# A change to a kernel

A Trainium2 kernel in raw Bass. Each change is traced through the code before it is run; then its result is given, and at the end why.

## The inputs

From the reference program:

~~~python
D_MODEL = 1024
BATCH = 1
SEQ = 256
DEPTH = 1
DEC_BATCH = 1
DEC_SEQ = 512
PAST_LEN = 128
GRID_W = 64
N_Q_HEADS = 8
N_KV_HEADS = 2
HEAD_DIM = 64
ATTN_W = N_Q_HEADS * HEAD_DIM
KV_W = N_KV_HEADS * HEAD_DIM
ROPE_THETA = 10000.0
Q_BLOCK = 128
SSD_HEADS = 8
SSD_HEAD_DIM = 64
D_INNER = SSD_HEADS * SSD_HEAD_DIM
SSD_GROUPS = 2
D_STATE = 128
D_CONV = 5
CHUNK = 128
CONV_CH = D_INNER + 2 * SSD_GROUPS * D_STATE
MIX_W = ATTN_W + D_INNER
_K0 = ATTN_W
_V0 = _K0 + KV_W
_Z0 = _V0 + KV_W
_XBC0 = _Z0 + D_INNER
_DT0 = _XBC0 + CONV_CH
IN_COLS = _DT0 + 2 * SSD_HEADS
N_EXPERTS = 16
CAPACITY_FACTOR = 2
D_EXPERT = 1024
PLE_DIM = 256
DN_ALPHA = (2.0 * DEPTH) ** 0.25
DN_BETA = (8.0 * DEPTH) ** -0.25
NORM_EPS = 1e-6
LN_EPS = 1e-5
kernel_name = "hymba_gqa_ssd_expert_choice_encoder"
~~~

The reference program's inputs, by name, type and shape:

~~~text
x_prompt: float32 [1, 256, 1024]
x_sample: float32 [1, 512, 1024]
p_prompt: float32 [1, 1, 256, 256]
p_sample: float32 [1, 1, 512, 256]
ln_in_g: float32 [1024]
ln_in_b: float32 [1024]
w_in: float32 [1, 1024, 2320]
q_norm_w: float32 [1, 64]
k_norm_w: float32 [1, 64]
conv_w: float32 [1, 5, 1024]
conv_b: float32 [1, 1024]
dt_bias: float32 [1, 2, 8]
a_log: float32 [1, 2, 8]
d_skip: float32 [1, 8]
ssd_norm_w: float32 [1, 512]
w_out: float32 [1, 1024, 1024]
ln1_g: float32 [1, 1024]
ln1_b: float32 [1, 1024]
w_router: float32 [1, 1024, 16]
w_e_gate: float32 [1, 16, 1024, 1024]
w_e_up: float32 [1, 16, 1024, 1024]
w_e_down: float32 [1, 16, 1024, 1024]
w_ple_gate: float32 [1, 1024, 1024]
b_ple_gate: float32 [1, 1024]
w_ple: float32 [1, 256, 1024]
ln2_g: float32 [1, 1024]
ln2_b: float32 [1, 1024]
~~~

## The kernel

This version passes the check below. Parts that the changes do not touch are left out, as marked.

~~~python
from contextlib import ExitStack
import numpy as np
import concourse.bass as bass
from concourse import mybir
ALU = mybir.AluOpType
ACT = mybir.ActivationFunctionType
F32 = mybir.dt.float32
F32R = mybir.dt.float32r
BF16 = mybir.dt.bfloat16
U32 = mybir.dt.uint32
I32 = mybir.dt.int32
X = mybir.AxisListType.X
P = 128
D = 1024
KD = D // P
HD = 64
NQ, NKV = 8, 2
NH = 8
GROUPS, HPG = 2, 4
NSTATE = 128
TAPS = 5
CONV = 1024
KC = CONV // P
NE = 16
PLE = 256
GRID_W = 64
THETA = 10000.0
NORM_EPS, LN_EPS = 1e-6, 1e-5
ALPHA = 2.0 ** 0.25
K0, V0, Z0, XBC0, DT0, IN_COLS = 512, 640, 768, 1280, 2304, 2320
NB = 6
NEG = -1e30
def shape_constants(lengths):
    i = np.arange(P)
    ident = np.eye(P)
    upto = (i[:, None] <= i[None, :]) * 1.0
    onward = (i[:, None] >= i[None, :]) * 1.0
    mask_f = np.where(upto > 0, 0.0, NEG)
    mask_b = np.where(onward > 0, 0.0, NEG)
    inv = THETA ** (-np.arange(HD // 4) / (HD // 4))
    cs = []
    for n in lengths:
        pos = np.stack([np.arange(n) // GRID_W, np.arange(n) % GRID_W], -1)
        ang = (pos[:, :, None] * inv).reshape(n // P, P, HD // 2)
        cs.append(np.stack([np.cos(ang), np.sin(ang)], 2))
    cs = np.concatenate(cs).transpose(1, 0, 2, 3).reshape(P, -1)
    return np.concatenate([ident, upto, onward, mask_f, mask_b, cs], 1).astype(np.float32)
def hymba_layer(nc, A, consts, out_prompt, out_sample):
    TP = A["x_prompt"].shape[1] // P
    TS = A["x_sample"].shape[1] // P
    NT = TP + TS
    T = NT * P
    SEQS = [(0, TP), (TP, TS)]
    CAPP, CAPS = TP * P * 2 // NE, TS * P * 2 // NE
    CAP = CAPP + CAPS
    PADW = TP * P + TS * P + 6
    CW = PADW - 4
    def conv_col(t):
        return t * P if t < TP else t * P + 2
    ctx = ExitStack()
    with ctx:
        def sb(name, shape, dt=F32):
            return ctx.enter_context(nc.sbuf_tensor(name, shape, dt))
        def sem(name):
            return ctx.enter_context(nc.semaphore(name))
        at = {}
        def sb_at(name, shape):
            t = sb(name, shape)
            at[name] = nc.sbuf_base - 4 * int(np.prod(shape[1:]))
            return t
        def over(name, base, skip, shape):
            return nc.alloc_sbuf_tensor_at(name, shape, F32R, offset=at[base] + 4 * skip).ap()
        ring = sb_at("ring", [P, 3, KD * 512])
        late = sb_at("late", [P, KC * (PADW + CW)])
        xa = sb_at("xa", [P, NT, D])
        xT = sb_at("xT", [P, KD, T])
        mix = sb_at("mix", [P, NT, D])
        kvd = sb("kvd", [P, NT, 272])
        cst = sb("cst", [P, 5 * P + NT * 64])
        gb_in = sb_at("gb_in", [P, 2, D])
        gB, bB = sb("gB", [P, D]), sb("bB", [P, D])
        ssdw = sb("ssdw", [P, 512])
        qkw = sb("qkw", [P, 2, HD])
        hpar = sb("hpar", [P, 3, 16])
        maskb = sb("maskb", [P, 2, P], BF16)
        identb = sb("identb", [P, P], BF16)
        ones = sb("ones", [P, P])
        wr = sb("wr", [P, KD, NE])
        cw = sb("cw", [P, KC, TAPS + 1])
        stats = sb("stats", [P, 2, 12])
        mv = sb("mv", [P, NT, 2])
        sd = sb("sd", [P, 2, NT])
        qks = sb("qks", [P, 2, 3, 10])
        dtw = sb("dtw", [P, 9, NT * 16])
        att = sb("att", [P, 3, NT * NQ])
        gss = sb("gss", [P, 3, NT * GROUPS])
        rt = sb("rt", [P, 1, NT * NE])
        rs6 = sb("rs6", [P, 3, NT])
        topv = sb("topv", [NE, CAP])
        topi = sb("topi", [NE, CAP], U32)
        gateT = sb("gateT", [CAP, NE])
        idxT = sb("idxT", [CAP, NE], I32)
        idx_now = sb("idx_now", [CAP, 2], I32)
        qksq = sb("qksq", [P, 640])
        ps = ctx.enter_context(nc.psum_tensor("ps", [P, 8, 512], F32))
        x1_rows = nc.dram_tensor("x1_rows", (T, D), F32, kind="Internal").ap()
        acc_rows = nc.dram_tensor("acc_rows", (T, D), F32, kind="Internal").ap()
        ident = cst[:, 0:P]
        topf = cst[0:NE, 3 * P:3 * P + CAP]
        upto, onward = cst[:, P:2 * P], cst[:, 2 * P:3 * P]
        masks = cst[:, 3 * P:5 * P]
        rope = cst[:, 5 * P:].rearrange("p (t c a f) -> p t c a f", t=NT, c=2, a=2)
        u_pad = late[:, 0:KC * PADW].rearrange("p (m c) -> p m c", m=KC)
        conv = late[:, KC * PADW:].rearrange("p (m c) -> p m c", m=KC)
        cw_rows = late[0:TAPS + 1, KC * PADW + 6 * CW:KC * PADW + 6 * CW + CONV]
        xtok = late[:, 0:NT * 512].rearrange("p (t c) -> p t c", t=NT)
        btok = late[:, NT * 512:NT * 768].rearrange("p (t c) -> p t c", t=NT)
        slot = [ring[:, j, :] for j in range(3)] + [late[:, j * 4096:(j + 1) * 4096] for j in range(3)]
# ... lines 119 to 124 left out
        NPREV = sum(n - 1 for _, n in SEQS)
        state = s0[:, 0:4 * NPREV * 256].rearrange("p (d g n c) -> p d g n c", d=2, g=2, n=NPREV)
        prob = s1[:, 0:2048].rearrange("p (b c) -> p b c", b=4)
        dec = s1[:, 2048:3072].rearrange("p (d h l) -> p d h l", d=2, h=HPG)
        msum = s1[:, 3072:3584].rearrange("p (h l) -> p h l", h=HPG)
        offm = s1[:, 3584:4096].rearrange("p (d c) -> p d c", d=2)
        xrows = late[:, KC * PADW:KC * PADW + 4 * CW]
        tri_r = over("tri_r", "late", NT * 768, [P, 2, P])
        a_r = [over(f"a_r{i}", "late", NT * 768 + 2 * P + i * NT * 16, [P, NT, 16]) for i in range(2)]
        probT = [xrows[:, 0:2048].rearrange("p (b c) -> p b c", b=4),
                 gb_in[:, :, :].rearrange("p a c -> p (a c)").rearrange("p (b c) -> p b c", b=4)]
        cbT = xrows[:, 2048:2176]
        yadd = xrows[:, 2176:2432]
        ysum = xrows[:, 2432:2688]
        ysq = xrows[:, 2688:2944]
        xsc = qksq[:, 0:512].rearrange("p (d c) -> p d c", d=2)
        rot = gb_in[:, 0, 0:512].rearrange("p (b c) -> p b c", b=2)
        mixf = mix[:, :, :].rearrange("p t c -> p (t c)")
        sig = mixf[:, 4 * D:5 * D].rearrange("p (b c) -> p b c", b=2)
        logitsT = gB[0:NE, 0:T]
        affw = [gB[0:NE, 0:T], bB[0:NE, 0:T]]
# ... lines 146 to 156 left out
        CH = 2 * D
        raw = [late[:, j * CH:(j + 1) * CH] for j in range(NB)]
        where = [("ring", 4), ("ring", 8), ("xT", 0), ("xT", 4), ("ring", 0), ("mix", 0)]
        high = [over(f"high{j}", b, o * D, [P, CH]) for j, (b, o) in enumerate(where)]
        where[3] = ("gb_in", -2)
# ... lines 162 to 172 left out
        s_prep = sem("s_prep")
# ... lines 174 to 193 left out
        s_cums = sem("s_cums")
# ... lines 195 to 209 left out
        s_edec = sem("s_edec")
# ... lines 211 to 214 left out
        s_cbs = sem("s_cbs")
# ... lines 216 to 273 left out
        COLS = {"q": (0, K0), "kv": (K0, 256), "z": (0, 512)}
        tr_units = [(s_xT, t + 1) for t in range(NT)] + [(s_cw, 1)] \
            + [(s_xB, t + 1) for t in range(NT)] + [(s_qkT, t + 1) for t in range(NT)]
        U_XB, U_QK = NT + 1, 2 * NT + 1
        att_units = [(t, 4 * i + j) for t in range(NT) for i in range(NKV) for j in range(4)]
        NU = len(att_units)
        NG = NU // 4
# ... lines 281 to 283 left out
        EARLY = 8
# ... lines 285 to 296 left out
        QC = D // (2 * P)
        FIRST, PER = 2 * QC, 3 * QC
        def buf(i):
            return i % NB
        def buf0(n):
            return (n + NB - FIRST % NB) % NB
        def seq(e, i):
            return PER * e + (FIRST - PER + i)
        def landed(e, i):
            before = [buf0(n) for n in range(FIRST)].count(buf(i))
            return 16 * (PER // NB) * (e - 1) + 16 * (before + 1 + i // NB)
        DT, ANEG, ACUM, NACUM, EA, WDEC, CD, W1, W2 = range(9)
        def d16(r):
            return dtw[:, r, :].rearrange("p (t c) -> p t c", t=NT)
        block = ctx.enter_context(nc.Block())
        class Chain:
            def __init__(self, eng, s):
                self.eng, self.s, self.n = eng, s, 0
            def step(self, ins):
                self.n += 1
                ins.then_inc(self.s, 1)
            def settle(self):
                self.eng.wait_ge(self.s, self.n)
            def link(self, ins):
                self.step(ins)
                self.settle()
        @block.sync
        def _(sp):
# ... lines 325 to 327 left out
            def xtile(name, i):
                return A[name][0][i * P:(i + 1) * P, :]
            def bc(ap):
                return ap.partition_broadcast(P)
            def load_x(t):
                src = xtile("x_prompt", t) if t < TP else xtile("x_sample", t - TP)
                sp.dma_start(xa[:, t, :], src).then_inc(s_xin[t], 16)
            load_x(0)
            sp.dma_start(cst[:, 0:P], consts[:, 0:P]).then_inc(s_const, 16)
            sp.dma_start(gA, bc(A["ln_in_g"])).then_inc(s_const, 16)
            sp.dma_start(bA, bc(A["ln_in_b"])).then_inc(s_const, 16)
# ... lines 339 to 343 left out
            sp.dma_start(wkv[:, :, 256:272],
                         win[:, :, DT0:IN_COLS]).then_inc(s_slot[1], 16)
            sp.dma_start(cst[:, P:], consts[:, P:]).then_inc(s_tab, 16)
            for t in range(3, NT):
                load_x(t)
# ... lines 349 to 364 left out
            def load_wout(j, h):
                c = slice(h * 512, (h + 1) * 512)
                for i in range(2):
                    rows = A["w_out"][0][i * 256:(i + 1) * 256, c].rearrange("(k p) c -> p k c", p=HD)
                    sp.dma_start(slotk[j][i * HD:(i + 1) * HD, 0:4, :], rows).then_inc(s_slot[j], 16)
                sp.dma_start(slotk[j][:, 4:8, :], wout[:, 4:8, c]).then_inc(s_slot[j], 16)
# ... lines 371 to 384 left out
            def load(j, w, e, q):
                sp.dma_start(raw[j].rearrange("p (k c) -> p k c", k=2),
                             w[e, :, 2 * q:2 * q + 2, :]).then_inc(s_raw[j], 16)
# ... lines 388 to 418 left out
            for s in s_acc:
                sp.wait_ge(s, 16 * NT)
        @block.gpsimd
        def _(pool):
            ch = Chain(pool, s_pool)
            nc.gpsimd.memset(ones[:], 1.0)
            for c0, w in ((0, 2), (2 + TP * P, 2), (4 + T, 2)):
                nc.gpsimd.memset(u_pad[:, :, c0:c0 + w], 0.0)
            pool.wait_ge(s_const, 16 * 3)
            pool.wait_ge(s_tab, 16)
            nc.gpsimd.tensor_copy(maskb[:], masks.rearrange("p (d l) -> p d l", d=2))
            nc.gpsimd.tensor_copy(identb[:], ident).then_inc(s_prep, 1)
            pool.wait_ge(s_xa, NT)
            for t in range(NT):
                pool.wait_ge(s_rr, t + 1)
                for src, h0, n, w in ((mix[:, t, 0:512], 0, NQ, 0), (kvd[:, t, 0:P], NQ, NKV, 1)):
                    v = src.rearrange("p (h c) -> p h c", c=HD)
                    rs = qks[:, t % 2, 2, h0:h0 + n].unsqueeze(2).broadcast_to([P, n, HD])
                    ch.link(nc.gpsimd.tensor_tensor(v, v, rs, ALU.mult))
                    wb = qkw[:, w, :].unsqueeze(1).broadcast_to([P, n, HD])
# ... lines 439 to 452 left out
                pool.wait_ge(s_rope, t + 1)
            pool.wait_ge(s_cums, 2)
            pool.wait_ge(s_xB, NT)
            for n, (d, t, g, i, first) in enumerate(upd):
# ... lines 457 to 463 left out
            pool.wait_ge(s_proj, len(groups))
            nc.gpsimd.memset(kz, 0.0).then_inc(s_kz, 1)
            def heads(ap):
                return ap.rearrange("p (h c) -> p h c", h=HPG)
            def normalise(u):
                L = seq_of[att_units[u][0]][1] * P
                pool.wait_ge(s_rc, u + 1)
                nc.gpsimd.tensor_scalar(prob[:, u % 4, 0:L], prob[:, u % 4, 0:L], att[:, 2, u:u + 1], None,
                                        ALU.mult).then_inc(s_pn, 1)
            def ssd_sums(n):
                t, g = ssd_units[n]
                pool.wait_ge(s_tfb, n + 1)
                if n:
                    pool.wait_ge(s_y, n)
                nc.gpsimd.tensor_tensor(msum, dec[:, 0], dec[:, 1], ALU.add).then_inc(s_m, 1)
                if n:
                    pool.wait_ge(s_yo, n)
# ... lines 481 to 489 left out
            def gate(n):
                t, g = ssd_units[n]
                pool.wait_ge(s_yo, n + 1)
                z = mix[:, t, 512 + g * 256:512 + (g + 1) * 256]
                nc.gpsimd.tensor_tensor(z, ysum, z, ALU.mult).then_inc(s_yz, 1)
            pool.wait_ge(s_param, 16 * 11)
            for i in range(NU + 1):
# ... lines 497 to 505 left out
            def gather():
                pool.indirect_dma_start(xe, None, x1_rows,
                                        bass.IndirectOffsetOnAxis(ap=idx_now[:, 0:1], axis=0)
                                        ).then_inc(s_gath, 16)
# ... lines 510 to 524 left out
            def scatter():
                pool.indirect_dma_start(acc_rows, bass.IndirectOffsetOnAxis(ap=idx_now[:, 1:2], axis=0),
                                        ye, None, compute_op=ALU.add).then_inc(s_scat, 16)
            def pick(col, e):
                return nc.gpsimd.tensor_copy(idx_now[:, col:col + 1], idxT[:, bass.ds(e, 1)])
# ... lines 530 to 548 left out
            for t in range(NT - 1):
                pool.wait_ge(s_ln_g, t + 1)
                nc.gpsimd.tensor_tensor(fin[:, t, :], fin[:, t, :], bB[:], ALU.add).then_inc(s_y2, 1)
        @block.scalar
        def _(act):
            ch = Chain(act, s_act)
            nvar = [0]
            def root():
                nvar[0] += 1
                act.wait_ge(s_var, nvar[0])
            def copy(o, i):
                return nc.scalar.activation(o, i, ACT.Copy)
            def x_std(t):
                root()
                nc.scalar.activation(sd[:, 0, t:t + 1], sd[:, 0, t:t + 1], ACT.Sqrt).then_inc(s_std, 1)
            def xT_out(t):
                act.wait_ge(s_tr, t + 1)
                b = 2 * (t % 2)
                for half in range(2):
                    last = copy(xT[:, 4 * half:4 * half + 4, t * P:(t + 1) * P],
                                ps[:, b + half, :].rearrange("p (k c) -> p k c", k=4))
                last.then_inc(s_xT, 1)
# ... lines 571 to 574 left out
            for g in groups:
# ... lines 576 to 579 left out
                if g[0] == "q":
                    copy(mix[:, g[1], 0:512].rearrange("p (j i c) -> p i j c", i=2, j=4),
                         bank.rearrange("p (i j c) -> p i j c", i=2, j=4)).then_inc(s_projo, 1)
                    if g[1] + 1 < NT:
                        xT_out(g[1] + 1)
                elif g[0] == "kv":
                    copy(kvd[:, g[1], :], bank[:, 0:272]).then_inc(s_projo, 1)
                elif g[0] == "xbc":
                    a, w = SEQS[g[2]]
                    c0 = 2 + a * P + 2 * g[2]
                    copy(u_pad[:, g[1], c0:c0 + w * P], bank[:, 0:w * P]).then_inc(s_projo, 1)
                    if g[2] == 1 and g[1] < NT:
                        root()
                        nc.scalar.activation(qks[:, g[1] % 2, 1, :], qks[:, g[1] % 2, 0, :],
                                             ACT.Sqrt).then_inc(s_std, 1)
                    if g[1:] == (NT, 1):
                        act.wait_ge(s_dt1, 1)
                        nc.scalar.activation(dtw[:, W1, :], dtw[:, W1, :], ACT.Exp)
                        nc.scalar.activation(hpar[:, 1, :], hpar[:, 1, :], ACT.Exp).then_inc(s_dt2, 1)
                        act.wait_ge(s_dt1, 2)
                        nc.scalar.activation(dtw[:, ACUM, :], dtw[:, W2, :], ACT.Ln).then_inc(s_dt2, 1)
                else:
                    if g[1] == 0:
                        for m in range(KC):
                            act.wait_ge(s_conv, m + 1)
                            nc.scalar.activation(conv[:, m, :], conv[:, m, :], ACT.Silu).then_inc(s_silu, 1)
                        act.wait_ge(s_proj, n + 1)
                    nc.scalar.activation(mix[:, g[1], 512:D], ps[:, 4 + n % 2, :], ACT.Silu).then_inc(s_projo, 1)
                    if g[1] == 0:
                        act.wait_ge(s_cums, 1)
                        nc.scalar.activation(dtw[:, EA, :], dtw[:, ACUM, :], ACT.Exp)
                        nc.scalar.activation(dtw[:, WDEC, :], dtw[:, W1, :], ACT.Exp)
                        nc.scalar.activation(dtw[:, CD, :], dtw[:, CD, :], ACT.Exp).then_inc(s_ecum, 1)
                    elif g[1] <= 3:
                        for t in (2 * g[1] - 2, 2 * g[1] - 1):
                            u = U_XB + t
                            act.wait_ge(s_tr, u + 1)
# ... lines 617 to 630 left out
            def probabilities(u):
                L = seq_of[att_units[u][0]][1] * P
                act.wait_ge(s_max, u + 1)
                if u >= 4:
                    act.wait_ge(s_pt, u - 3)
                nc.scalar.activation(prob[:, u % 4, 0:L], ps[:, u % 3, 0:L], ACT.Exp,
                                     bias=att[:, 0, u:u + 1], scale=HD ** -0.5,
                                     accum_out=att[:, 1, u:u + 1]).then_inc(s_exp, 1)
            def decays(n, d):
                t, g = ssd_units[n]
                act.wait_ge(s_dec, n + 1)
                if n:
                    act.wait_ge(s_m, n)
                for h in range(HPG):
                    c = d * NH + g * HPG + h
                    last = nc.scalar.activation(dec[:, d, h], ps[:, 5 + d, h * P:(h + 1) * P],
                                                ACT.Exp, bias=d16(NACUM)[:, t, c:c + 1])
                last.then_inc(s_edec, 1)
            def squares(n):
                t, g = ssd_units[n]
                act.wait_ge(s_yz, n + 1)
                if n:
                    act.wait_ge(s_gs, n)
                nc.scalar.activation(ysq, mix[:, t, 512 + g * 256:512 + (g + 1) * 256], ACT.Square,
                                     accum_out=gss[:, 0, n:n + 1]).then_inc(s_gs, 1)
            def group_root(a, b):
                root()
                nc.scalar.activation(gss[:, 1, a:b], gss[:, 1, a:b], ACT.Sqrt).then_inc(s_std, 1)
            for i in range(NU + 1):
                if i < NU:
                    probabilities(i)
                if i % 2 == 0 and i:
                    u = i - 1
                    act.wait_ge(s_rc, u + 1)
                    v = prob[:, u % 4, 0:seq_of[att_units[u][0]][1] * P]
                    nc.scalar.activation(v, v, ACT.Copy, scale=att[:, 2, u:u + 1]).then_inc(s_pna, 1)
                if i < NU:
                    if i % 4 < 2:
# ... lines 669 to 675 left out
            def mix_turned(t):
                act.wait_ge(s_tr, 3 * NT + 1 + t + 1)
                copy(xT[:, 4:8, t * P:(t + 1) * P],
                     ps[:, t % 4, :].rearrange("p (k c) -> p k c", k=4)).then_inc(s_mixT, 1)
# ... lines 680 to 686 left out
            def sigmoid(u):
                act.wait_ge(s_pg, u + 1)
                if u >= 2:
                    act.wait_ge(s_acc[u % 2], 16 * (u // 2))
                nc.scalar.activation(sig[:, u % 2, :], ps[:, 2 * (u % 2), :], ACT.Sigmoid).then_inc(s_sig, 1)
# ... lines 692 to 706 left out
            act.wait_ge(s_lgd, 1)
            nc.scalar.activation(rt[:, 0, :], rt[:, 0, :], ACT.Exp).then_inc(s_lge, 1)
            def split(j, landings):
                act.wait_ge(s_raw[j], landings)
                copy(high[j], raw[j]).then_inc(s_high, 1)
            def split0(n):
                if n >= NB:
                    act.wait_ge(s_used, n - NB + 1)
                split(buf0(n), 16 * (n // NB + 1))
            def split_next(e, i):
                act.wait_ge(s_used, seq(e, i) - NB + 1)
                split(buf(i), landed(e, i))
            def high8(dst, done):
                for half in range(2):
                    last = copy(dst[0][:, 4 * half:4 * half + 4, :],
                                ps[:, 6 + half, 0:4 * CAP].rearrange("p (k c) -> p k c", k=4))
                last.then_inc(done, 1)
            def rows_high(e):
                act.wait_ge(s_xeT_p, e + 1)
                high8(xeT, s_xeT_h)
            def hid_high(e):
                act.wait_ge(s_hT_p, e + 1)
                high8(hidT, s_hT_h)
            def silu(e, first=False):
                act.wait_ge(s_used, (QC if first else seq(e, QC)))
                nc.scalar.activation(hid, ps[0:CAP, 0:2, :].rearrange("p b c -> p (b c)"),
                                     ACT.Silu).then_inc(s_hs, 1)
# ... lines 734 to 781 left out
            for t in range(NT):
# ... lines 783 to 785 left out
                nc.scalar.activation(fin[:, t, :], fin[:, t, :], ACT.Identity, bias=mv[:, t, 1:2],
                                     scale=sd[:, 1, t:t + 1]).then_inc(s_ln_z, 1)
        @block.vector
        def _(dve):
            ch = Chain(dve, s_dve)
            nroot = [0]
            def ln_stats(t, src, eps):
                for half in range(2):
                    ch.step(nc.vector.bn_stats(stats[:, t % 2, 6 * half:6 * half + 6],
                                               src[:, half * 512:(half + 1) * 512]))
                ch.settle()
                ch.link(nc.vector.bn_aggr(mv[:, t, :], stats[:, t % 2, :]))
                nc.vector.tensor_scalar(sd[:, 0, t:t + 1], mv[:, t, 1:2], eps, None, ALU.add).then_inc(s_var, 1)
            def ln_apply(t, x, o, g, b, done, landed=None):
                nroot[0] += 1
                dve.wait_ge(s_std, nroot[0])
                ch.link(nc.vector.reciprocal(sd[:, 1, t:t + 1], sd[:, 0, t:t + 1]))
                ch.link(nc.vector.tensor_scalar(o, x, mv[:, t, 0:1], sd[:, 1, t:t + 1], ALU.subtract, ALU.mult))
                if landed:
                    dve.wait_ge(*landed)
                ch.link(nc.vector.tensor_tensor(o, o, g[:], ALU.mult))
                nc.vector.tensor_tensor(o, o, b[:], ALU.add).then_inc(done, 1)
            for t in range(NT):
                dve.wait_ge(s_xin[t], 16)
# ... lines 810 to 816 left out
            def qk_rms(t):
# ... lines 818 to 826 left out
                nc.vector.tensor_scalar(qks[:, t % 2, 0, :], qks[:, t % 2, 0, :], 1.0 / HD, NORM_EPS, ALU.mult,
                                        ALU.add).then_inc(s_var, 1)
                nroot[0] += 1
                dve.wait_ge(s_std, nroot[0])
                nc.vector.reciprocal(qks[:, t % 2, 2, :], qks[:, t % 2, 1, :]).then_inc(s_rr, 1)
            def conv_tile(m):
                dve.wait_ge(s_projo, gidx["xbc", m, 1] + 1)
                ch.link(nc.vector.tensor_scalar(conv[:, m, :], u_pad[:, m, 0:CW], cw[:, m, 0:1],
                                                cw[:, m, TAPS:TAPS + 1], ALU.mult, ALU.add))
                for j in range(1, TAPS):
                    ins = nc.vector.scalar_tensor_tensor(conv[:, m, :], u_pad[:, m, j:j + CW], cw[:, m, j:j + 1],
                                                         conv[:, m, :], ALU.mult, ALU.add)
                    if j == TAPS - 1:
                        ins.then_inc(s_conv, 1)
                    else:
                        ch.link(ins)
            dve.wait_ge(s_param, 16 * 11)
            dve.wait_ge(s_prep, 1)
            def dt_first():
                raw = kvd[:, :, 256:272]
                ch.link(nc.vector.tensor_tensor(d16(DT), raw, hpar[:, 0, :].unsqueeze(1).broadcast_to([P, NT, 16]),
                                                ALU.add))
                nc.vector.scalar_tensor_tensor(dtw[:, W1, :], dtw[:, DT, :], -1.0, dtw[:, DT, :], ALU.mult,
                                               ALU.min).then_inc(s_dt1, 1)
                dve.wait_ge(s_dt2, 1)
                nc.vector.tensor_scalar(dtw[:, W2, :], dtw[:, W1, :], 1.0, None, ALU.add).then_inc(s_dt1, 1)
                dve.wait_ge(s_dt1, 2)
            for m in range(KC):
# ... lines 855 to 869 left out
                                           hpar[:, 1, :].unsqueeze(1).broadcast_to([P, NT, 16]), ALU.mult,
                                           ALU.mult).then_inc(s_a, 1)
            conv_tile(KC - 1)
            dve.wait_ge(s_tab, 16)
            dve.wait_ge(s_conv, KC)
            dve.wait_ge(s_a, 1)
            nc.vector.tensor_copy(tri_r, cst[:, P:3 * P].rearrange("p (d l) -> p d l", d=2))
            ch.link(nc.vector.tensor_copy(a_r[0], d16(ANEG)))
            nc.vector.tensor_tensor(a_r[1], d16(ANEG), a_r[0], ALU.subtract).then_inc(s_ar, 1)
            dve.wait_ge(s_cum, 1)
            cum = ps[:, 6, 0:NT * 16].rearrange("p (d t h) -> p t d h", d=2, h=NH)
            tot = ps[:, 7, 0:NT * 16]
            a4 = dtw[:, ACUM, :].rearrange("p (t d h) -> p t d h", d=2, h=NH)
            ch.step(nc.vector.tensor_copy(dtw[:, CD, :], tot))
            ch.link(nc.vector.tensor_copy(a4, cum))
            ch.step(nc.vector.tensor_scalar(dtw[:, NACUM, :], dtw[:, ACUM, :], -1.0, None, ALU.mult))
            nc.vector.tensor_tensor(dtw[:, W1, :], dtw[:, CD, :], dtw[:, ACUM, :], ALU.subtract).then_inc(s_cums, 1)
            dve.wait_ge(s_ecum, 1)
            nc.vector.tensor_tensor(dtw[:, WDEC, :], dtw[:, WDEC, :], dtw[:, DT, :], ALU.mult).then_inc(s_cums, 1)
            for n, (d, t, g, i, first) in enumerate(upd):
                dve.wait_ge(s_st, n + 1)
                new = state[:, d, g, i, :]
                prod = ps[:, 6 + n % 2, 0:256]
                if first:
                    nc.vector.tensor_copy(new, prod).then_inc(s_sts, 1)
                else:
# ... lines 896 to 899 left out
                    ch.link(nc.vector.tensor_tensor(o, old, w.unsqueeze(2).broadcast_to([P, HPG, HD]), ALU.mult))
                    nc.vector.tensor_tensor(new, new, prod, ALU.add).then_inc(s_sts, 1)
            def row_max(u):
                L = seq_of[att_units[u][0]][1] * P
                dve.wait_ge(s_sc, u + 1)
                ch.link(nc.vector.reduce_max(att[:, 2, u:u + 1], ps[:, u % 3, 0:L], X))
                nc.vector.tensor_scalar(att[:, 0, u:u + 1], att[:, 2, u:u + 1], -(HD ** -0.5), None,
                                        ALU.mult).then_inc(s_max, 1)
            def pt_out(u):
                n = seq_of[att_units[u][0]][1]
                dve.wait_ge(s_pt, u + 1)
                if u >= 8:
                    dve.wait_ge(s_pv, u // 4 - 1)
                nc.vector.tensor_copy(probT[u // 4 % 2][:, 0:n, (u % 4) * P:(u % 4 + 1) * P],
                                      ps[:, 3, 0:n * P].rearrange("p (b c) -> p b c", c=P)).then_inc(s_pts, 1)
            def att_out(G):
                t, i = G // NKV, G % NKV
                dve.wait_ge(s_pv, G + 1)
                nc.vector.tensor_copy(mix[i * HD:(i + 1) * HD, t, 0:512],
                                      ps[i * HD:(i + 1) * HD, 4, :]).then_inc(s_ao, 1)
            def weights(n):
                t, g = ssd_units[n]
                dve.wait_ge(s_cb, n + 1)
                if n:
                    dve.wait_ge(s_tfb, n)
                nc.vector.tensor_copy(cbT, ps[:, 7, 0:P]).then_inc(s_cbs, 1)
                dve.wait_ge(s_cbs, n + 1)
                dve.wait_ge(s_edec, 2 * n + 2)
                for d in range(2):
                    for h in range(HPG):
                        c = d * NH + g * HPG + h
                        v = dec[:, d, h]
                        last = nc.vector.scalar_tensor_tensor(v, v, d16(DT)[:, t, c:c + 1], cbT,
                                                              ALU.mult, ALU.mult)
                last.then_inc(s_tfb, 1)
                dve.wait_ge(s_off, n + 1)
                if n:
                    dve.wait_ge(s_t, n)
                for d in range(2):
                    if (d, t) in prev_at:
# ... lines 940 to 945 left out
            def y_out(n):
                dve.wait_ge(s_y, n + 1)
                dve.wait_ge(s_t, n + 1)
                if n:
                    dve.wait_ge(s_yz, n)
                nc.vector.tensor_tensor(ysum, yadd, ps[:, 7, 0:256], ALU.add).then_inc(s_yo, 1)
            def group_var(a, b):
                dve.wait_ge(s_gs, b)
                nc.vector.tensor_scalar(gss[:, 1, a:b], gss[:, 0, a:b], 1.0 / 256, NORM_EPS, ALU.mult,
                                        ALU.add).then_inc(s_var, 1)
            def group_scale(a, b):
                nroot[0] += 1
                dve.wait_ge(s_std, nroot[0])
                ch.link(nc.vector.reciprocal(gss[:, 2, a:b], gss[:, 1, a:b]))
            def group_norm(n):
                t, g = ssd_units[n]
                y = mix[:, t, 512 + g * 256:512 + (g + 1) * 256]
                nc.vector.scalar_tensor_tensor(y, y, gss[:, 2, n:n + 1], ssdw[:, g * 256:(g + 1) * 256],
                                               ALU.mult, ALU.mult).then_inc(s_ssd, 1)
# ... lines 965 to 989 left out
            for t in range(NT):
                dve.wait_ge(s_o, t + 1)
                b = 4 + 2 * (t % 2)
                nc.vector.scalar_tensor_tensor(xa[:, t, :], xa[:, t, :], ALPHA,
                                               ps[:, b:b + 2, :].rearrange("p b c -> p (b c)"),
                                               ALU.mult, ALU.add).then_inc(s_res, 1)
                dve.wait_ge(s_res, t + 1)
                ln_stats(t, xa[:, t, :], LN_EPS)
                ln_apply(t, xa[:, t, :], xa[:, t, :], gB, bB, s_x1)
            def base(u):
                h, t = ple_units[u]
                dve.wait_ge(s_sig, u + 1)
                b = sig[:, u % 2, :]
                ch.link(nc.vector.tensor_tensor(b, b, ps[:, 2 * (u % 2) + 1, :], ALU.mult))
                nc.vector.scalar_tensor_tensor(b, xa[:, t, h * 512:(h + 1) * 512], ALPHA, b, ALU.mult,
                                               ALU.add).then_inc(s_base, 1)
            base(0)
            base(1)
# ... lines 1008 to 1033 left out
            ch.link(nc.vector.tensor_copy(topf[:, CAPP:CAP], topi[:, CAPP:CAP]))
            nc.vector.tensor_scalar(topf[:, CAPP:CAP], topf[:, CAPP:CAP], float(TP * P), None, ALU.add).then_inc(s_top, 1)
            base(5)
            base(6)
            dve.wait_ge(s_topT, 1)
            nc.vector.tensor_copy(idxT[:], ps[0:CAP, 5, 0:NE]).then_inc(s_idx, 1)
            nc.vector.tensor_copy(gateT[:], ps[0:CAP, 5, NE:2 * NE]).then_inc(s_idx, 1)
            def split(j):
                nc.vector.tensor_tensor(low[j], raw[j], high[j], ALU.subtract).then_inc(s_low, 1)
            def split0(n):
                dve.wait_ge(s_high, n + 1)
                split(buf0(n))
            def split_next(e, i):
                dve.wait_ge(s_high, seq(e, i) + 1)
                split(buf(i))
# ... lines 1049 to 1052 left out
            def low8(dst, ready, n, done):
                dve.wait_ge(ready, n)
                for half in range(2):
                    k = slice(4 * half, 4 * half + 4)
                    last = nc.vector.tensor_tensor(
                        dst[1][:, k, :], ps[:, 6 + half, 0:4 * CAP].rearrange("p (k c) -> p k c", k=4),
                        dst[0][:, k, :], ALU.subtract)
                last.then_inc(done, 1)
            def rows_low(e):
                low8(xeT, s_xeT_h, e + 1, s_xeT)
            def hid_low(e):
                low8(hidT, s_hT_h, e + 1, s_hT)
            def hidden(e, first=False):
                dve.wait_ge(s_used, (2 * QC if first else seq(e, 2 * QC)))
                dve.wait_ge(s_hs, e + 1)
                nc.vector.tensor_tensor(hid, hid, ps[0:CAP, 2:4, :].rearrange("p b c -> p (b c)"),
                                        ALU.mult).then_inc(s_hid, 1)
            def ye_out(e, gate, first=False):
                if not first:
                    dve.wait_ge(s_scat, 16 * e)
                dve.wait_ge(s_used, seq(e + 2, 0) if not isinstance(e, int) or e < NE - 1 else seq(NE, QC))
                nc.vector.tensor_scalar(ye, ps[0:CAP, 4:6, :].rearrange("p b c -> p (b c)"), gate, None,
                                        ALU.mult).then_inc(s_ye, 1)
# ... lines 1076 to 1124 left out
            def last_stats(t):
                dve.wait_ge(s_fin[t], 16)
                ln_stats(t, fin[:, t, :], LN_EPS)
            def last_scalars(t):
                nroot[0] += 1
                dve.wait_ge(s_std, nroot[0])
                ch.link(nc.vector.reciprocal(sd[:, 1, t:t + 1], sd[:, 0, t:t + 1]))
                nc.vector.tensor_scalar(mv[:, t, 1:2], mv[:, t, 0:1], sd[:, 1, t:t + 1], -1.0, ALU.mult,
                                        ALU.mult).then_inc(s_ln_s, 1)
# ... lines 1134 to 1141 left out
            dve.wait_ge(s_ln_g, NT)
            nc.vector.tensor_tensor(fin[:, NT - 1, :], fin[:, NT - 1, :], bB[:], ALU.add).then_inc(s_y2_last, 1)
        @block.tensor
        def _(pe):
# ... lines 1146 to 1160 left out
            def eight(src):
                return [[(j * P, src[:, (4 * half + j) * P:(4 * half + j + 1) * P]) for j in range(4)]
                        for half in range(2)]
# ... lines 1164 to 1212 left out
            def cumulate():
                pe.wait_ge(s_a, 1)
                pe.wait_ge(s_projo, gidx["z", 0])
                pe.wait_ge(s_tab, 16)
                nc.tensor.matmul(ps[:, 6, 0:NT * NH], upto, an[:, :, 0:NH], start=True, stop=True)
                nc.tensor.matmul(ps[:, 6, NT * NH:2 * NT * NH], onward, an[:, :, NH:16], start=True, stop=True)
                pe.wait_ge(s_prep, 1)
                nc.tensor.matmul(ps[:, 7, 0:NT * 16], ones[:], dtw[:, ANEG, :], start=True,
                                 stop=True).then_inc(s_cum, 1)
            def x_token_major(t):
                c = conv_col(t)
                pe.wait_ge(s_silu, KC)
                unit([[(m * P, conv[:, m, c:c + P]) for m in range(4)],
                      [(m * P, conv[:, 4 + m, c:c + P]) for m in range(2)]])
            def chunk_state(n):
                d, t, g, i, first = upd[n]
                pe.wait_ge(s_ws, n + 1)
                pe.wait_ge(s_xB, NT)
                if n >= 2:
                    pe.wait_ge(s_sts, n - 1)
                else:
                    pe.wait_ge(s_cums, 1)
                nc.tensor.matmul(ps[:, 6 + n % 2, 0:256], btok[:, t, g * P:(g + 1) * P], xsc[:, n % 2, :],
                                 start=True, stop=True).then_inc(s_st, 1)
            pe.wait_ge(s_slot[1], 48)
            for t, g in enumerate(z_groups):
# ... lines 1239 to 1250 left out
            def scores(u):
                t, h = att_units[u]
                a, n = seq_of[t]
                if u >= 3:
                    pe.wait_ge(s_exp, u - 2)
                nc.tensor.matmul(ps[:, u % 3, 0:n * P], qT[:, h % 4, t * P:(t + 1) * P],
                                 kz[:, h // 4, a * P:(a + n) * P], start=True, stop=True).then_inc(s_sc, 1)
            def turn(u):
                n = seq_of[att_units[u][0]][1]
                if u % 2:
                    pe.wait_ge(s_pna, u // 2 + 1)
                else:
                    pe.wait_ge(s_pn, u // 2 + 1)
                if u:
                    pe.wait_ge(s_pts, u)
                for b in range(n):
                    last = nc.tensor.transpose(ps[:, 3, b * P:(b + 1) * P], prob[:, u % 4, b * P:(b + 1) * P], ident)
                last.then_inc(s_pt, 1)
            def pv(G):
                a, n = seq_of[G // NKV]
                pe.wait_ge(s_pts, 4 * G + 4)
                if G:
                    pe.wait_ge(s_ao, G)
                for b in range(n):
                    last = nc.tensor.matmul(ps[:, 4, :], kvd[:, a + b, P:2 * P], probT[G % 2][:, b, :],
                                            start=(b == 0), stop=(b == n - 1))
                last.then_inc(s_pv, 1)
            def decay(n):
                t, g = ssd_units[n]
                if n:
                    pe.wait_ge(s_offm, n)
                    pe.wait_ge(s_edec, 2 * n)
                for d in range(2):
                    bank = ps[:, 5 + d, :]
                    for h in range(HPG):
                        c = d * NH + g * HPG + h
                        nc.tensor.matmul(bank[:, h * P:(h + 1) * P], identb[:], maskb[:, d, :],
                                         start=True, stop=False)
                        for i in range(2):
                            last = nc.tensor.matmul(bank[:, h * P:(h + 1) * P],
                                                    a_r[i][:, t, c:c + 1].broadcast_to([P, P]), tri_r[:, d, :],
                                                    start=False, stop=(i == 1))
                last.then_inc(s_dec, 1)
            def cb(n):
                t, g = ssd_units[n]
                cc = conv_col(t)
                if n:
                    pe.wait_ge(s_yo, n)
                nc.tensor.matmul(ps[:, 7, 0:P], conv[:, 4 + g, cc:cc + P],
                                 conv[:, 6 + g, cc:cc + P], start=True, stop=True).then_inc(s_cb, 1)
            def before(n):
                t, g = ssd_units[n]
                cc = conv_col(t)
                pe.wait_ge(s_edec, 2 * n + 2)
                for d in range(2):
                    if (d, t) in prev_at:
                        last = nc.tensor.matmul(ps[:, 5, d * 256:(d + 1) * 256], conv[:, 6 + g, cc:cc + P],
                                                state[:, d, g, prev_at[d, t], :], start=True, stop=True)
                last.then_inc(s_off, 1)
            def y(n):
                t, g = ssd_units[n]
                pe.wait_ge(s_m, n + 1)
                for h in range(HPG):
                    last = nc.tensor.matmul(ps[:, 7, h * HD:(h + 1) * HD], msum[:, h],
                                            xtok[:, t, (g * HPG + h) * HD:(g * HPG + h + 1) * HD],
                                            start=True, stop=True)
                last.then_inc(s_y, 1)
# ... lines 1318 to 1339 left out
            def mix_turn(t):
                pe.wait_ge(s_ssd, 2 * t + 2)
                if t >= 4:
                    pe.wait_ge(s_mixT, t - 3)
                for j in range(4):
                    last = nc.tensor.transpose(ps[:, t % 4, j * P:(j + 1) * P],
                                               mix[:, t, 512 + j * P:512 + (j + 1) * P], ident)
                last.then_inc(s_tr, 1)
# ... lines 1348 to 1361 left out
            def x1_turn(t):
                pe.wait_ge(s_x1, t + 1)
                if t < 2:
                    pe.wait_ge(s_pT, 1)
                else:
                    pe.wait_ge(s_x1T, t - 1)
                b = 2 * (t % 2)
                for j in range(KD):
                    last = nc.tensor.transpose(ps[:, b + j // 4, (j % 4) * P:(j % 4 + 1) * P],
                                               xa[:, t, j * P:(j + 1) * P], ident)
                last.then_inc(s_tr, 1)
# ... lines 1373 to 1441 left out
            nc.tensor.transpose(ps[0:CAP, 5, 0:NE], topf[:], ident[0:NE, 0:NE])
            nc.tensor.transpose(ps[0:CAP, 5, NE:2 * NE], topv[:], ident[0:NE, 0:NE]).then_inc(s_topT, 1)
            for u in range(6, 2 * NT - 1):
                ple_unit(u)
            def turn8(src, done):
                for j in range(KD):
                    last = nc.tensor.transpose(ps[:, 6 + j // 4, (j % 4) * CAP:(j % 4 + 1) * CAP],
                                               src[:, j * P:(j + 1) * P], ident[0:CAP, 0:CAP])
                last.then_inc(done, 1)
            def rows_turn(e):
                pe.wait_ge(s_gath, 16 * (e + 1))
                turn8(xe, s_xeT_p)
            def hid_turn(e):
                pe.wait_ge(s_hid, e + 1)
                turn8(hid, s_hT_p)
            def chunk(lhs, bank, q, j, n):
                pe.wait_ge(s_low, n + 1)
                for i in range(2):
                    k = 2 * q + i
                    for h in range(2):
                        c = slice(i * D + h * 512, i * D + (h + 1) * 512)
                        o = ps[0:CAP, bank + h, :]
                        nc.tensor.matmul(o, lhs[0][:, k, :], high[j][:, c], start=(k == 0), stop=False)
                        nc.tensor.matmul(o, lhs[0][:, k, :], low[j][:, c], start=False, stop=False)
                        last = nc.tensor.matmul(o, lhs[1][:, k, :], high[j][:, c], start=False,
                                                stop=(k == KD - 1))
                last.then_inc(s_used, 1)
            def gate(e):
                pe.wait_ge(s_xeT, e + 1)
                pe.wait_ge(s_hs, e)
                for q in range(QC):
                    chunk(xeT, 0, q, buf(q), seq(e, q))
            def up(e):
                pe.wait_ge(s_hid, e)
                for q in range(QC):
                    chunk(xeT, 2, q, buf(QC + q), seq(e, QC + q))
            def down(e, first=False, mid=None):
                pe.wait_ge(s_hT, e + 1)
                if not first:
                    pe.wait_ge(s_ye, e)
                for q in range(QC):
                    if q == QC // 2 and mid:
                        mid()
                    chunk(hidT, 4, q, buf(2 * QC + q), seq(e + 1, 2 * QC + q))
# ... lines 1486 to 1517 left out
NAMES = ["x_prompt", "x_sample", "p_prompt", "p_sample", "ln_in_g", "ln_in_b", "w_in", "q_norm_w",
# ... lines 1519 to 1521 left out
def kernel(**inputs):
# ... lines 1523 to 1526 left out
    for name in NAMES:
        a = np.ascontiguousarray(inputs[name])
        arrays[f"in_{name}"] = a
        A[name] = nc.dram_tensor(f"in_{name}", a.shape, mybir.dt.from_np(a.dtype), kind="ExternalInput").ap()
# ... lines 1531 to 1533 left out
    consts = nc.dram_tensor("shape_constants", c.shape, F32, kind="ExternalInput").ap()
    outs = [nc.dram_tensor(f"out_{i}", (1, n, D), F32, kind="ExternalOutput").ap()
# ... lines 1536 to 1540 left out
~~~

## The check

Each version is built for the chip and then run in the instruction-level simulator with its race detector on. The run must end, and the outputs must be finite and agree with the reference within bounds. A version can fail by a data race, a semaphore race, a deadlock, NaN or inf, wrong values, a read of memory that it has not written, or a refusal by the build. The simulator fills memory that was never written with NaN and refuses most reads of bytes that still belong to an earlier tile.

## Change 1, to the kernel above

~~~diff
--- before.py
+++ after.py
@@ -6,7 +6,6 @@
 ACT = mybir.ActivationFunctionType
 F32 = mybir.dt.float32
 F32R = mybir.dt.float32r
-BF16 = mybir.dt.bfloat16
 U32 = mybir.dt.uint32
 I32 = mybir.dt.int32
 X = mybir.AxisListType.X
@@ -29,14 +28,11 @@
 ALPHA = 2.0 ** 0.25
 K0, V0, Z0, XBC0, DT0, IN_COLS = 512, 640, 768, 1280, 2304, 2320
 NB = 6
-NEG = -1e30
 def shape_constants(lengths):
     i = np.arange(P)
     ident = np.eye(P)
     upto = (i[:, None] <= i[None, :]) * 1.0
     onward = (i[:, None] >= i[None, :]) * 1.0
-    mask_f = np.where(upto > 0, 0.0, NEG)
-    mask_b = np.where(onward > 0, 0.0, NEG)
     inv = THETA ** (-np.arange(HD // 4) / (HD // 4))
     cs = []
     for n in lengths:
@@ -44,7 +40,7 @@
         ang = (pos[:, :, None] * inv).reshape(n // P, P, HD // 2)
         cs.append(np.stack([np.cos(ang), np.sin(ang)], 2))
     cs = np.concatenate(cs).transpose(1, 0, 2, 3).reshape(P, -1)
-    return np.concatenate([ident, upto, onward, mask_f, mask_b, cs], 1).astype(np.float32)
+    return np.concatenate([ident, upto, onward, cs], 1).astype(np.float32)
 def hymba_layer(nc, A, consts, out_prompt, out_sample):
     TP = A["x_prompt"].shape[1] // P
     TS = A["x_sample"].shape[1] // P
@@ -76,14 +72,12 @@
         xT = sb_at("xT", [P, KD, T])
         mix = sb_at("mix", [P, NT, D])
         kvd = sb("kvd", [P, NT, 272])
-        cst = sb("cst", [P, 5 * P + NT * 64])
+        cst = sb("cst", [P, 3 * P + NT * 64])
         gb_in = sb_at("gb_in", [P, 2, D])
         gB, bB = sb("gB", [P, D]), sb("bB", [P, D])
         ssdw = sb("ssdw", [P, 512])
         qkw = sb("qkw", [P, 2, HD])
         hpar = sb("hpar", [P, 3, 16])
-        maskb = sb("maskb", [P, 2, P], BF16)
-        identb = sb("identb", [P, P], BF16)
         ones = sb("ones", [P, P])
         wr = sb("wr", [P, KD, NE])
         cw = sb("cw", [P, KC, TAPS + 1])
@@ -106,10 +100,10 @@
         x1_rows = nc.dram_tensor("x1_rows", (T, D), F32, kind="Internal").ap()
         acc_rows = nc.dram_tensor("acc_rows", (T, D), F32, kind="Internal").ap()
         ident = cst[:, 0:P]
-        topf = cst[0:NE, 3 * P:3 * P + CAP]
+        topf = cst[0:NE, P:P + CAP]
         upto, onward = cst[:, P:2 * P], cst[:, 2 * P:3 * P]
-        masks = cst[:, 3 * P:5 * P]
-        rope = cst[:, 5 * P:].rearrange("p (t c a f) -> p t c a f", t=NT, c=2, a=2)
+        tri = cst[:, P:3 * P].rearrange("p (d l) -> p d l", d=2)
+        rope = cst[:, 3 * P:].rearrange("p (t c a f) -> p t c a f", t=NT, c=2, a=2)
         u_pad = late[:, 0:KC * PADW].rearrange("p (m c) -> p m c", m=KC)
         conv = late[:, KC * PADW:].rearrange("p (m c) -> p m c", m=KC)
         cw_rows = late[0:TAPS + 1, KC * PADW + 6 * CW:KC * PADW + 6 * CW + CONV]
@@ -133,10 +127,10 @@
         a_r = [over(f"a_r{i}", "late", NT * 768 + 2 * P + i * NT * 16, [P, NT, 16]) for i in range(2)]
         probT = [xrows[:, 0:2048].rearrange("p (b c) -> p b c", b=4),
                  gb_in[:, :, :].rearrange("p a c -> p (a c)").rearrange("p (b c) -> p b c", b=4)]
-        cbT = xrows[:, 2048:2176]
-        yadd = xrows[:, 2176:2432]
-        ysum = xrows[:, 2432:2688]
-        ysq = xrows[:, 2688:2944]
+        cbT = xrows[:, 2048:2304].rearrange("p (d l) -> p d l", d=2)
+        yadd = xrows[:, 2304:2560]
+        ysum = xrows[:, 2560:2816]
+        ysq = xrows[:, 2816:3072]
         xsc = qksq[:, 0:512].rearrange("p (d c) -> p d c", d=2)
         rot = gb_in[:, 0, 0:512].rearrange("p (b c) -> p b c", b=2)
         mixf = mix[:, :, :].rearrange("p t c -> p (t c)")
@@ -423,11 +417,10 @@
             ch = Chain(pool, s_pool)
             nc.gpsimd.memset(ones[:], 1.0)
             for c0, w in ((0, 2), (2 + TP * P, 2), (4 + T, 2)):
-                nc.gpsimd.memset(u_pad[:, :, c0:c0 + w], 0.0)
+                last = nc.gpsimd.memset(u_pad[:, :, c0:c0 + w], 0.0)
+            last.then_inc(s_prep, 1)
             pool.wait_ge(s_const, 16 * 3)
             pool.wait_ge(s_tab, 16)
-            nc.gpsimd.tensor_copy(maskb[:], masks.rearrange("p (d l) -> p d l", d=2))
-            nc.gpsimd.tensor_copy(identb[:], ident).then_inc(s_prep, 1)
             pool.wait_ge(s_xa, NT)
             for t in range(NT):
                 pool.wait_ge(s_rr, t + 1)
@@ -607,6 +600,7 @@
                     nc.scalar.activation(mix[:, g[1], 512:D], ps[:, 4 + n % 2, :], ACT.Silu).then_inc(s_projo, 1)
                     if g[1] == 0:
                         act.wait_ge(s_cums, 1)
+                        nc.scalar.activation(dtw[:, W2, :], dtw[:, DT, :], ACT.Ln)
                         nc.scalar.activation(dtw[:, EA, :], dtw[:, ACUM, :], ACT.Exp)
                         nc.scalar.activation(dtw[:, WDEC, :], dtw[:, W1, :], ACT.Exp)
                         nc.scalar.activation(dtw[:, CD, :], dtw[:, CD, :], ACT.Exp).then_inc(s_ecum, 1)
@@ -639,6 +633,7 @@
             def decays(n, d):
                 t, g = ssd_units[n]
                 act.wait_ge(s_dec, n + 1)
+                act.wait_ge(s_cums, 2)
                 if n:
                     act.wait_ge(s_m, n)
                 for h in range(HPG):
@@ -873,7 +868,7 @@
             dve.wait_ge(s_tab, 16)
             dve.wait_ge(s_conv, KC)
             dve.wait_ge(s_a, 1)
-            nc.vector.tensor_copy(tri_r, cst[:, P:3 * P].rearrange("p (d l) -> p d l", d=2))
+            nc.vector.tensor_copy(tri_r, tri)
             ch.link(nc.vector.tensor_copy(a_r[0], d16(ANEG)))
             nc.vector.tensor_tensor(a_r[1], d16(ANEG), a_r[0], ALU.subtract).then_inc(s_ar, 1)
             dve.wait_ge(s_cum, 1)
@@ -885,6 +880,7 @@
             ch.step(nc.vector.tensor_scalar(dtw[:, NACUM, :], dtw[:, ACUM, :], -1.0, None, ALU.mult))
             nc.vector.tensor_tensor(dtw[:, W1, :], dtw[:, CD, :], dtw[:, ACUM, :], ALU.subtract).then_inc(s_cums, 1)
             dve.wait_ge(s_ecum, 1)
+            nc.vector.tensor_tensor(dtw[:, NACUM, :], dtw[:, NACUM, :], dtw[:, W2, :], ALU.add)
             nc.vector.tensor_tensor(dtw[:, WDEC, :], dtw[:, WDEC, :], dtw[:, DT, :], ALU.mult).then_inc(s_cums, 1)
             for n, (d, t, g, i, first) in enumerate(upd):
                 dve.wait_ge(s_st, n + 1)
@@ -922,15 +918,16 @@
                 dve.wait_ge(s_cb, n + 1)
                 if n:
                     dve.wait_ge(s_tfb, n)
-                nc.vector.tensor_copy(cbT, ps[:, 7, 0:P]).then_inc(s_cbs, 1)
+                nc.vector.tensor_tensor(cbT, ps[:, 7, 0:P].unsqueeze(1).broadcast_to([P, 2, P]), tri,
+                                        ALU.mult).then_inc(s_cbs, 1)
                 dve.wait_ge(s_cbs, n + 1)
                 dve.wait_ge(s_edec, 2 * n + 2)
                 for d in range(2):
                     for h in range(HPG):
                         c = d * NH + g * HPG + h
                         v = dec[:, d, h]
-                        last = nc.vector.scalar_tensor_tensor(v, v, d16(DT)[:, t, c:c + 1], cbT,
-                                                              ALU.mult, ALU.mult)
+                        last = nc.vector.scalar_tensor_tensor(v, v, d16(DT)[:, t, c:c + 1], cbT[:, d, :],
+                                                              ALU.min, ALU.mult)
                 last.then_inc(s_tfb, 1)
                 dve.wait_ge(s_off, n + 1)
                 if n:
@@ -1284,12 +1281,10 @@
                     bank = ps[:, 5 + d, :]
                     for h in range(HPG):
                         c = d * NH + g * HPG + h
-                        nc.tensor.matmul(bank[:, h * P:(h + 1) * P], identb[:], maskb[:, d, :],
-                                         start=True, stop=False)
                         for i in range(2):
                             last = nc.tensor.matmul(bank[:, h * P:(h + 1) * P],
                                                     a_r[i][:, t, c:c + 1].broadcast_to([P, P]), tri_r[:, d, :],
-                                                    start=False, stop=(i == 1))
+                                                    start=(i == 0), stop=(i == 1))
                 last.then_inc(s_dec, 1)
             def cb(n):
                 t, g = ssd_units[n]
~~~

### Trace

1. Hunks in order.
   - `BF16`, `NEG`, `mask_f`, `mask_b` are removed, and the constants become `[ident, upto, onward, cs]`.
   - `cst` narrows to `3 * P + NT * 64`. `maskb` and `identb` go.
   - `topf` moves to `cst[0:NE, P:P + CAP]`, `rope` starts at `3 * P`, and `tri` is new.
   - `cbT` doubles, and `yadd`, `ysum`, `ysq` shift inside `xrows`.
   - Pool: `s_prep` rides on the last `u_pad` memset.
   - ACT: `Ln` of row DT into row W2, and `decays` waits for `s_cums` 2.
   - DVE: `tri_r` copies `tri`; NACUM gains W2; `cbT` is masked; the `dec` update becomes min, then mult.
   - PE: `decay` drops the bf16 mask matmul in banks 5 and 6.

2. Sizes. SEQ 256 and DEC_SEQ 512 give TP=2, TS=4, NT=6, T=768. CAP = 32+64 = 96, PADW = 774, CW = 770. `cst` is 384+384 = 768 columns. The constants array has 384 + 6*64 = 768 columns, so `cst[:, P:]` and `consts[:, P:]` agree. Rope starts at 384 in both. `nc.sbuf_base` is read as each `sb_at` buffer is made, so `at["gb_in"]` follows the 1024-byte shift of `cst`. SBUF use only shrinks.

3. `xrows` is `late` from 8*774 = 6192 for 4*770 = 3080 columns. `cbT` takes 2048:2304, `yadd` 2304:2560, `ysum` 2560:2816, `ysq` 2816:3072. The last end, 3072, is under 3080, so `conv` row 4, read by `cb`, is untouched. `probT[0]` ends at 2048. `tri_r` is at 4608:4864 and `a_r` at 4864:5056, both below 6192. In `late` terms the grown tail is 9136:9264, inside the same 4096-column slot (8192:12288) and the same `raw[4]` (8192:10240) that held the old `ysq`. Reuse by those loads therefore gains no new buffer. Users of these columns on left-out lines are not visible.

4. `topf` now shares columns 128:224 with `upto` and `tri`. Could it be overwritten before the last reader? The visible readers of those columns are PE `cumulate` (finished before `s_cum`, which DVE waits on), the DVE copy into `tri_r`, and the DVE `cbT` product in `weights`. `topf` is written by DVE in the routing phase, after all `weights` calls and many semaphore round trips (`s_tfb`, `s_o`, `s_res`). The last `cbT` product is explicitly awaited by `dve.wait_ge(s_cbs, n + 1)`. `ident` at 0:128 and rope from 384 lie outside 128:224. The hazard is closed.

5. `s_prep`. Its count stays 1, for waits of 1 on DVE and PE. Does the earlier increment drop a needed order? It must cover `ones` and three `u_pad` memsets. Each Q7 core takes its instructions in sequence, and the Trainium skill's GPSIMD reference says that an instruction completes when all eight cores are done. Completion of the third `u_pad` memset thus covers the earlier ones. The increment no longer implies `s_tab` or `s_const`. The DVE read of `tri` has its own `dve.wait_ge(s_tab, 16)`, PE `cumulate` has `pe.wait_ge(s_tab, 16)`, and Pool keeps both waits before its later work. `identb` and `maskb` have no reader left in the printed code.

6. W2. DVE writes 1+exp into W2 and signals `s_dt1` 2; ACT reads it by `Ln` into ACUM. The new ACT `Ln` overwrites W2 after `s_cums` 1. DVE computed ANEG from DT before `s_a`, and `s_cums` 1 comes after that, so DT is complete when `Ln` reads it. Left-out DVE lines (855 to 869) before `s_a` precede the same signal. Any other W2 reader would be on unseen lines. The `Ln` itself has no increment, but the third Exp after it carries `s_ecum`, and ACT is strict FIFO.

7. NACUM. First write: `ch.step(... NACUM ... -1.0 ...)`, never settled before the new in-place add. Is the read-after-write exposed? The next DVE instruction, writing W1, carries `s_cums` 1. ACT waits for it and later raises `s_ecum`. DVE waits `s_ecum` 1 before the add. The first NACUM write precedes the W1 instruction in DVE's FIFO, so the round trip orders it. The add is followed by the WDEC product with `s_cums` 2, and `decays` waits for exactly 2. WDEC does not read NACUM, so no unfenced pair arises between the neighbours.

8. Deadlock by the new wait? `s_cums` 2 needs only `s_ecum`, raised by ACT in z group 0, before the loop `for i in range(NU + 1)` that follows. DVE reaches the increment before its `upd` loop. The wait can be met. `s_cums` totals 2, raised by DVE alone; the waits of 1 and 2 are threshold waits on an ordered producer.

9. PE `decay`. For each h, i=0 has start True and i=1 has start False. Columns 0:128, 128:256, 256:384 and 384:512 of bank 5+d are filled in turn. The start of h=1 clears written-bits of the whole bank, but h=0 has already finished accumulating, so its data stay. Operands are the float32r pair as before. The wait for `s_ar` is not on printed lines; the old code read the same `a_r` and `tri_r` in the same places.

10. Values. The bank holds cum[l] in every row s. The bias is -cum[s] + ln dt[s]. The exponent gives dt[s]*exp(cum[l]-cum[s]). For d=0, kept entries have s<=l, where the difference is at most 0; for d=1, s>=l with the reversed cumulative sum gives the same sign. So min with dt[s] leaves kept entries unchanged up to rounding. `cbT[:, d, :]` is CB times `upto` or `onward`, the same sets the masks kept. The old product exp*dt*CB is reproduced. `decays` still reads only NACUM, while EA and WDEC do not use the altered row.

11. Masked entries. There the difference is positive, and the exponent no longer carries -1e30. With |A|*dt summed over 127 positions above about 88, exp overflows to inf in `dec`. Does it reach the output as NaN? `scalar_tensor_tensor(v, v, dt, cbT[:, d, :], ALU.min, ALU.mult)` applies min first: min(inf, dt) = dt, then dt*0 = 0. No inf*0 is formed. `msum` reads `dec` only after `s_tfb`. An inf can thus exist only between ACT and DVE, if the drawn A and dt are that large; the Trainium skill does not say whether a simulator objects. A second case would be a dt of 0: ln gives -inf, and exp of it gives 0, again harmless downstream. Ordinary dt values are far above that.

12. Legality. The `cbT` product has one PSUM input with a step of 0 over d, one SBUF input `tri`, and an SBUF output [P,2,P]. The Trainium skill's PSUM page allows one PSUM tensor input for VectorE. The min/mult has a [P,1] fp32 scalar and two SBUF tensors starting at partition 0. PE's `y(n)` overwrites bank 7 only after `s_m`, which needs `s_tfb` n+1, which follows the `cbT` read. `cbT` is rewritten only after `s_tfb` n. Both are ordered.

13. Weighing. No ordering, size or arithmetic fault was found. The riskiest new access is the in-place NACUM add and its read in `decays`, closed by `dve.wait_ge(s_ecum, 1)` and `act.wait_ge(s_cums, 2)`. The remaining doubt is a transient inf in the masked half of `dec`, which min removes before use but which a strict finite check could report. A pass is forecast, with E as the main alternative.

Verdict before the run: it passes the check (chance of passing: 75 in 100).

### Result

The version produced NaN or inf.

~~~text
NonfiniteError: dt.float32@ps_set+2816:[[4096, 128], [1, 128]]_acted has 617 nonfinite elements, 3.765869140625%
~~~

## Trying a fix

Step 11 found this fault. Offset 2816 is 5*512 + 256: bank 5, d=0, h=2 in `decays`. The `_acted` value is the Exp result; 617 of 128*128 elements is the printed 3.7659%. The exponent must be bounded before `ACT.Exp`.

~~~diff
--- before.py
+++ after.py
@@ -639,6 +639,11 @@
                 for h in range(HPG):
                     c = d * NH + g * HPG + h
-                    last = nc.scalar.activation(dec[:, d, h], ps[:, 5 + d, h * P:(h + 1) * P],
-                                                ACT.Exp, bias=d16(NACUM)[:, t, c:c + 1])
+                    ch.step(nc.scalar.activation(dec[:, d, h], ps[:, 5 + d, h * P:(h + 1) * P],
+                                                 ACT.Relu, bias=d16(ACUM)[:, t, c:c + 1], scale=-1.0))
+                ch.settle()
+                for h in range(HPG):
+                    c = d * NH + g * HPG + h
+                    last = nc.scalar.activation(dec[:, d, h], dec[:, d, h],
+                                                ACT.Exp, bias=d16(W2)[:, t, c:c + 1], scale=-1.0)
                 last.then_inc(s_edec, 1)
             def squares(n):
~~~

`Relu` keeps cum[s] - cum[l] where CB is kept and gives 0 where it is masked; `Exp` then cannot exceed dt beyond rounding. `ch.settle()` orders the in-place read, and `s_cums` 2 covers ACUM and W2. The NACUM sum loses this reader but stays harmless. Risks are an unseen writer of W2, an unseen use of `s_act`, or a later fault that the stop hid. A pass is likely. Chance of passing: 85 in 100.

The patched version passed the check.

The pass bears out bounding the exponent before `ACT.Exp`; the patched version was not run on a chip. The patch cures the fault, since no masked exponent can now exceed ln dt. It adds one ScalarE pass per head in each direction, and a `settle()` between `Relu` and `Exp`. The NACUM sum has no printed reader left, and `ALU.min` is redundant up to rounding. That no left-out line writes W2 or uses `s_act` otherwise was a guess.

## Why change 1 failed

The check's rule decides: NaN or inf fails, and the message shows that this covers an intermediate ScalarE result as well as the outputs. Before the change, `maskb` put -1e30 into the exponent, so exp gave 0. On a chip (not run) `ALU.min` comes before the zero of `cbT`, so an inf would become dt and then 0. Likely only the checker objects.

The trace in hindsight. Step 11 is where the forecast went wrong. It reached the overflow, then closed it because "No inf*0 is formed". The check lists NaN or inf as a failure of its own, beside wrong values, and the min on VectorE runs after the ScalarE result exists, so it could not shield that result.

Step 11 also left the size as "if the drawn A and dt are that large". A sum of |A|*dt over up to 127 positions needs only about 0.7 per position to pass 88. The input values are not printed, so certainty was out of reach, yet step 13 had reason to rank a failure by NaN or inf higher.

Steps 7, 8 and 10 hold: the NACUM add is ordered, the new wait can be met, and the kept entries have the intended values. The ln of a zero dt, raised in step 11, is not what the message reports. Yet "again harmless downstream" was no defence there either, because the -inf would itself be a nonfinite ScalarE result. The patched version still computes that ln.

To carry over. When a change moves a mask from before an exponential to after it, bound the exponent on the masked side: a later min or zero multiply does not help if the check rejects inf in intermediate results.
